# A change to a kernel

A Trainium2 kernel in raw Bass. Each change is traced through the code before it is run; then its result is given, and at the end why.

## The inputs

From the reference program:

~~~python
D_MODEL = 1024
BATCH = 1
SEQ = 512
DEPTH = 2
D_MIX = D_MODEL
SSD_WIDTH = D_MIX // 2
SSD_HEADDIM = 64
SSD_HEADS = SSD_WIDTH // SSD_HEADDIM
SSD_GROUPS = 2
SSD_HEADS_PER_GROUP = SSD_HEADS // SSD_GROUPS
SSD_STATE = 128
SSD_XBC = SSD_WIDTH + 2 * SSD_GROUPS * SSD_STATE
CONV_WIDTH = 4
CHUNK = 128
ATTN_WIDTH = D_MIX - SSD_WIDTH
DIFF_HEAD_DIM = 64
DIFF_HEADS = ATTN_WIDTH // (2 * DIFF_HEAD_DIM)
DIFF_V_DIM = 2 * DIFF_HEAD_DIM
ATTN_QK = DIFF_HEADS * 2 * DIFF_HEAD_DIM
ATTN_V = DIFF_HEADS * DIFF_V_DIM
Q_BLOCK = 128
ROPE_THETA = 10000.0
D_FF = -(-(8 * D_MODEL) // (3 * 256)) * 256
IN_SPLITS = (SSD_WIDTH, SSD_XBC, SSD_HEADS, ATTN_QK, ATTN_QK, ATTN_V)
D_IN_PROJ = SSD_WIDTH + SSD_XBC + SSD_HEADS + 2 * ATTN_QK + ATTN_V
ALPHA = (2 * DEPTH) ** 0.25
BETA = (8 * DEPTH) ** -0.25
N_MOD = 6
EPS = 1e-5
kernel_name = 'hymba_ssd_diffattn_deepnorm_adaln'
_drawn_inputs = setup_inputs
def setup_inputs(seed: int = 0) -> dict:
    key = jax.random.key(seed)
    ks = jax.random.split(key, 22)
    f32 = jnp.float32
    L = DEPTH
    def nrm(k, shape, scale):
        return jax.random.normal(k, shape, f32) * scale
    x = nrm(ks[0], (BATCH, SEQ, D_MODEL), 1.0)
    c = nrm(ks[1], (BATCH, D_MODEL), 1.0)
    w_mod = nrm(ks[2], (L, D_MODEL, N_MOD * D_MODEL), 0.01)
    b_mod = nrm(ks[3], (L, N_MOD * D_MODEL), 0.01)
    w_in = nrm(ks[4], (L, D_MODEL, D_IN_PROJ), D_MODEL ** -0.5)
    conv_w = nrm(ks[5], (L, CONV_WIDTH, SSD_XBC), CONV_WIDTH ** -0.5)
    conv_b = nrm(ks[6], (L, SSD_XBC), 0.02)
    dt0 = jnp.exp(jax.random.uniform(ks[7], (L, SSD_HEADS), f32, math.log(1e-3), math.log(1e-1)))
    dt_bias = dt0 + jnp.log(-jnp.expm1(-dt0))
    a_log = jnp.log(jax.random.uniform(ks[8], (L, SSD_HEADS), f32, 1.0, 16.0))
    d_skip = 1.0 + nrm(ks[9], (L, SSD_HEADS), 0.02)
    ssd_norm_w = 1.0 + nrm(ks[10], (L, SSD_WIDTH), 0.02)
    lam_qk = nrm(ks[11], (L, 4, DIFF_HEAD_DIM), 0.1)
    attn_norm_w = 1.0 + nrm(ks[12], (L, DIFF_V_DIM), 0.02)
    w_out = nrm(ks[13], (L, D_MIX, D_MODEL), BETA * D_MIX ** -0.5)
    ln1_g = 1.0 + nrm(ks[14], (L, D_MODEL), 0.02)
    ln1_b = nrm(ks[15], (L, D_MODEL), 0.02)
    w_gate_up = nrm(ks[16], (L, D_MODEL, 2 * D_FF), D_MODEL ** -0.5)
    w_down = nrm(ks[17], (L, D_FF, D_MODEL), BETA * D_FF ** -0.5)
    ln2_g = 1.0 + nrm(ks[18], (L, D_MODEL), 0.02)
    ln2_b = nrm(ks[19], (L, D_MODEL), 0.02)
    return {'x': x, 'c': c, 'w_mod': w_mod, 'b_mod': b_mod, 'w_in': w_in,
            'conv_w': conv_w, 'conv_b': conv_b, 'dt_bias': dt_bias, 'a_log': a_log,
            'd_skip': d_skip, 'ssd_norm_w': ssd_norm_w, 'lam_qk': lam_qk,
            'attn_norm_w': attn_norm_w, 'w_out': w_out, 'ln1_g': ln1_g, 'ln1_b': ln1_b,
            'w_gate_up': w_gate_up, 'w_down': w_down, 'ln2_g': ln2_g, 'ln2_b': ln2_b}
def setup_inputs(seed=0):
    import zlib
    import numpy as np
    out = dict(_drawn_inputs(seed))
    spreads = {}
    factors = {'b_mod': 3.553, 'conv_b': 5.262, 'd_skip': 8.0, 'ssd_norm_w': 8.0, 'attn_norm_w': 8.0}
    for name, (base, spread) in spreads.items():
        noise = np.random.default_rng([zlib.crc32(name.encode()), seed]).standard_normal(out[name].shape)
        drawn = base * np.exp(spread * noise) if base else spread * noise
        out[name] = __import__('jax').numpy.asarray(drawn.astype(out[name].dtype))
    for name, factor in factors.items():
        out[name] = (out[name] * factor).astype(out[name].dtype)
    return out
~~~

## The kernel

This version passes the check below. Parts that the changes do not touch are left out, as marked.

~~~python
import math
from contextlib import ExitStack
import numpy as np
import concourse.bass as bass
from concourse import mybir
F32 = mybir.dt.float32
F32R = mybir.dt.float32r
BF16 = mybir.dt.bfloat16
ALU = mybir.AluOpType
ACT = mybir.ActivationFunctionType
AXX = mybir.AxisListType.X
P = 128
LAYERS = 2
D = 1024
SEQ = 512
CH = SEQ // P
KD = D // P
HEADS = 8
HDIM = 64
AH = 4
D_FF = 2816
FT = D_FF // P
EPS = 1e-5
# ... lines 24 to 30 left out
MLP_G = FT // 2
U_MLP = 32
U_OUT = 24
U_DOWN = U_MLP + 4 * MLP_G
DOWN_SLABS = FT // 2
# ... lines 36 to 38 left out
MOD_A = [2] * 4 + [1] * 8 + [0] * 17 + [2, 2, 4]
MOD_DOWN = 12
C_BMOD, C_LN1G, C_LN1B, C_LN2G, C_LN2B = 0, 48, 56, 64, 72
C_CONVW, C_CONVB, C_ATTNW, C_DTB, C_ALOG, C_DSKIP = 80, 112, 120, 121, 129, 137
# ... lines 43 to 51 left out
def raw_of(l, u):
    if u >= UNITS:
        return raw_of(l + 1, u - UNITS)
    if l == 0:
# ... lines 56 to 59 left out
        at = front + sum(MOD_A) + U_MLP
# ... lines 61 to 68 left out
def group_of(u):
    if u < U_OUT:
        return u // 4, u % 4, 4
    if u < U_MLP:
        return G_OUT + (u - U_OUT) // 2, (u - U_OUT) % 2, 2
    if u < U_DOWN:
        return G_MLP + (u - U_MLP) // 4, u % 4, 4
    return NG - 2 + (u - U_DOWN) // DOWN_SLABS, (u - U_DOWN) % DOWN_SLABS, DOWN_SLABS
STEP_COUNT = AH * CH + 2
AHEAD_OF_OUT = 9
FIRST_STEP_AT = 39
Z_PAIR = U_OUT - 2
BETWEEN = {17: [("dt", 0)]}
# ... lines 82 to 98 stand in the diff
        base = nc.sbuf_base
        base += -base % 32
        used = [0]
        def place(name, shape, dt, at=None):
            size = int(np.prod(shape[1:])) * (2 if dt == BF16 else 4)
            off = used[0] if at is None else at
            if at is None:
                used[0] += size + (-size) % 32
            return nc.alloc_sbuf_tensor_at(name, shape, dt, offset=base + off)
        KB = 1024
        xr = place("residual", [P, KD, SEQ], F32)
# ... lines 110 to 123 left out
        yt = place("y_tok", [P, CH, SEQ], F32, F0 + 40 * KB)
# ... lines 125 to 138 left out
        ssdw_row = place("ssdw_row", [P, SEQ], F32, F0 + 84 * KB)
# ... lines 140 to 169 left out
        expa = place("expa", [P, LAYERS, HEADS], F32)
        lam = place("lam", [P, LAYERS, 4], F32)
# ... lines 172 to 177 stand in the diff
        assert base + used[0] <= nc.sbuf_usable_end, (used[0], nc.sbuf_usable_end - base)
        ps = ctx.enter_context(nc.psum_tensor("ps", [P, 8, SEQ], F32))
        def sem(name):
            return ctx.enter_context(nc.semaphore(name))
# ... lines 182 to 187 left out
        ssdw_loaded = sem("ssdw_loaded")
# ... lines 189 to 240 left out
        gated = sem("gated")
        gate_sq = sem("gate_sq")
# ... lines 243 to 248 stand in the diff
        qk_done = sem("qk_done")
        nb_ready = sem("nb_ready")
# ... lines 251 to 281 left out
        def wait_loaded(eng, r, it=0, step=0):
            eng.wait_ge(raw_loaded[r % RING], 16 * (r // RING + 1) + (16 * step // RING) * it)
# ... lines 284 to 297 left out
        def _(sp):
# ... lines 299 to 309 left out
            def room(r, it=0, step=0):
                if r >= RING:
                    sp.wait_ge(slab_split, r - RING + 1 + step * it)
# ... lines 313 to 329 left out
            for l in range(LAYERS):
# ... lines 331 to 335 left out
                for u in range(U_MLP):
# ... lines 337 to 340 left out
                    if u == 24:
                        sp.wait_ge(rope_done, 8 * (l + 1))
                        sp.dma_start(ssdw_row[:, :], ssdw[l]).then_inc(ssdw_loaded, 16)
# ... lines 344 to 359 left out
        def _(pe):
            def slab(l, u, act_hi, act_lo, ready, weights_move=False, bank_free=None, it=0, slabs=1):
                g, j, n = group_of(u)
                step = raw_step(l)
                k0 = 4 if g in (G_OUT + 2, G_OUT + 3) else 0
                pe.wait_ge(slab_split, raw_of(l, u + slabs - 1) + 1 + step * it)
# ... lines 366 to 397 left out
            def mod_reduce(i, it=0):
# ... lines 399 to 405 left out
                for j in range(4):
                    last = pe.matmul(ps[:, mod_bank(i), j:j + 1], macc[:, j * P:(j + 1) * P], ones[:, 0:1],
                                     start=True, stop=True)
                last.then_inc(mod_mm, 1)
            def dt_project(l):
                pe.wait_ge(wdt_ready, l + 1)
                for k in range(KD):
                    for i, (w, a) in enumerate([(wdt_hi, h_hi), (wdt_lo, h_hi), (wdt_hi, h_lo)]):
                        last = pe.matmul(ps[0:HEADS, 7, :], w[:, k, :], a[:, k, :], start=(k == 0 and i == 0),
                                         stop=(k == KD - 1 and i == 2))
                last.then_inc(dt_mm, 1)
            def dt_turn(l, _):
                pe.wait_ge(dt_copied, l + 1)
                for c in range(CH):
                    last = pe.transpose(ps[:, 7, c * HEADS:(c + 1) * HEADS], dtF[0:HEADS, c * P:(c + 1) * P],
                                        ident[0:HEADS, 0:HEADS])
                last.then_inc(dt_turned, 1)
# ... lines 423 to 426 left out
            def ssd_first(l, c):
# ... lines 428 to 440 left out
                for b in range(2):
# ... lines 442 to 444 left out
                    for e in range(4):
                        col = c * HEADS + 4 * b + e
                        last = pe.matmul(bank[:, e, :], dts[:, DAA, col:col + 1].to_broadcast([P, P]), tri,
                                         start=False, stop=(e == 3), skip_group_check=True)
                last.then_inc(ssd_p1, 1)
            def ssd_second(l, c):
# ... lines 451 to 456 left out
                if c > 0:
                    for g in range(2):
                        gd = slice(g * 256, (g + 1) * 256)
                        pe.matmul(ps[:, 5, gd], bcF[:, 2 + g, tok], state[:, gd], start=True, stop=True)
                pe.wait_ge(tok_copied, CH * l + c + 1)
                for g in range(2):
                    gd = slice(g * 256, (g + 1) * 256)
                    last = pe.matmul(ps[:, 6, gd], b_tok[:, c, g * P:(g + 1) * P], xdec[:, gd], start=True, stop=True)
                last.then_inc(ssd_p2, 1)
            def qk(l, t):
                i, h = divmod(t, AH)
                if t < AH:
                    pe.wait_ge(rope_done, 8 * l + AH + h + 1)
                    pe.wait_ge(kpad_ready, AH * l + h + 1)
                if t == 0:
                    pe.wait_ge(ssd_d2, CH * (l + 1))
                else:
                    pe.wait_ge(exp_done, 16 * l + t)
                n = (i + 1) * P
                for m in range(2):
                    pe.matmul(ps[:, 4 + m, 0:n], q[:, h, i * P:(i + 1) * P], kpad[:, m, h, 0:n], start=True, stop=False,
                              skip_group_check=True)
                    last = pe.matmul(ps[:, 4 + m, i * P:n], maskb[:, :], identb[:, :], start=False, stop=True,
                                     skip_group_check=True)
                last.then_inc(qk_done, 1)
            def turn_w(l, t):
# ... lines 483 to 488 left out
                for j in range(t // AH + 1):
                    last = pe.transpose(ps[:, 6, j * P:(j + 1) * P], prob[:, t % 2, 0, j * P:(j + 1) * P], ident)
                last.then_inc(wt_mm, 1)
            def pv(l, t):
# ... lines 493 to 499 left out
                for j in range(i + 1):
                    last = pe.matmul(ps[:, 7, h * P:(h + 1) * P], wT[:, t % 2, j, :], v[:, j, h * P:(h + 1) * P],
                                     start=(j == 0), stop=(j == i))
                last.then_inc(pv_done, 1)
            def turn_o(l, i):
                pe.wait_ge(o_scaled, CH * l + i + 1)
                pe.wait_ge(wt_ready, 16 * l + min(4 * i + 5, 16))
                for h in range(AH):
                    last = pe.transpose(ps[:, 6, h * P:(h + 1) * P], o_tok[:, h * P:(h + 1) * P], ident)
                last.then_inc(tro_mm, 1)
            def step_a(l, t):
                if t < 16:
                    qk(l, t)
                if 1 <= t <= 16:
                    turn_w(l, t - 1)
            def step_b(l, t):
                if t >= 5 and t % 4 == 1:
                    turn_o(l, (t - 5) // 4)
                if 1 <= t <= 16:
                    pv(l, t - 1)
# ... lines 520 to 525 stand in the diff
            def ln_sums(n):
                for i, (src, done) in enumerate(((s1, ln_s1), (s2, ln_s2))):
                    pe.wait_ge(done, (KD - 1) * (n + 1))
                    for c in range(CH):
                        last = pe.matmul(ps[:, 4, 4 * i + c:4 * i + c + 1], src[:, c * P:(c + 1) * P], meancol[:, :],
                                         start=True, stop=True)
                last.then_inc(ln_stats, 1)
            def ln_spread(n):
                for i in range(2):
                    pe.wait_ge(ln_diag, 2 * n + i + 1)
                    pe.matmul(ps[:, 5 + i, :], ones, diag[:, i, :, :], start=True, stop=True).then_inc(ln_rows, 1)
# ... lines 537 to 543 stand in the diff
            for l in range(LAYERS):
                def h_tile(k, e=2 * l):
# ... lines 546 to 562 left out
                }
                for u in range(U_MLP):
# ... lines 565 to 572 stand in the diff
                        step_b(l, STEP_COUNT - 1)
                    if l == 0:
# ... lines 575 to 577 left out
                    if u - 1 in (Z_PAIR, U_OUT + 4, U_OUT + 6):
                        continue
                    if u < U_OUT:
# ... lines 581 to 618 left out
        def _(act):
            chained = [0]
            def chain(ins):
                chained[0] += 1
                ins.then_inc(act_chain, 1)
                act.wait_ge(act_chain, chained[0])
            def hi(l, u, it=0):
                if UNITS * l + u >= LAYERS * UNITS:
                    return
                s = UNITS * l + u
                r = raw_of(l, u)
                wait_loaded(act, r, it, raw_step(l))
                wait_used(act, s - RING, it)
                act.activation(w_hi[:, s % RING, :, :], raw[:, r % RING, :, :], ACT.Copy).then_inc(hi_ready, 1)
            def affine(e, k):
# ... lines 634 to 643 left out
                act.activation(h32[:, k % 2, :], xr[:, k, :], ACT.Identity, bias=vecs[:, VB, k:k + 1],
                               scale=vecs[:, VG, k:k + 1]).then_inc(h32_ready, 1)
                act.wait_ge(h32_ready, 8 * e + k + 1)
                act.activation(h_hi[:, k, :], h32[:, k % 2, :], ACT.Copy).then_inc(h_hi_ready, 1)
            def conv_evac(l, t):
# ... lines 649 to 653 left out
                act.activation(dst, ps[:, t % 4, :], ACT.Identity, bias=prm[:, l, C_CONVB + t:C_CONVB + t + 1],
                               scale=prm[:, l, C_CONVW + 4 * t + 3:C_CONVW + 4 * t + 4]).then_inc(conv_raw, 1)
# ... lines 656 to 661 left out
            def qk_evac(l, t):
                act.wait_ge(bank_done, 4 * (NG * l + 2 + t // 4) + t % 4 + 1)
                dst = q[:, t, :] if t < 4 else kpad[:, 0, t - 4, :]
                act.activation(dst, ps[:, t % 4, :], ACT.Copy).then_inc(qk_raw, 1)
            def z_tanhs(l, c):
                act.wait_ge(bank_done, 4 * (NG * l + 5) + c + 1)
                act.activation(zs[:, c, :], ps[:, c, :], ACT.Tanh, scale=0.5).then_inc(z_tanh, 1)
            def gate_squares(l, c):
# ... lines 670 to 676 stand in the diff
                act.activation(xs_tok[:, c, :], ps[:, 6, :], ACT.Copy)
                act.activation(b_tok[:, c, :], ps[:, 7, 256:512], ACT.Copy).then_inc(tok_copied, 1)
                if c:
                    act.wait_ge(m_ready, CH * l + c)
                for hh in range(HEADS):
                    col = c * HEADS + hh
                    last = act.activation(lm[:, hh, :], ps[:, 4 + hh // 4, (hh % 4) * P:(hh % 4 + 1) * P], ACT.Exp,
                                          bias=dts[:, DN, col:col + 1])
                last.then_inc(l_ready, 1)
            def exps(l, t):
# ... lines 687 to 691 left out
                for m in range(2):
                    last = act.activation(prob[:, t % 2, m, 0:n], ps[:, 4 + m, 0:n], ACT.Exp,
                                          bias=att[:, 0, 2 * h + m:2 * h + m + 1], scale=0.125,
                                          accum_out=att[:, 1, 2 * h + m:2 * h + m + 1])
                last.then_inc(exp_done, 1)
            def wt_copy(l, t):
# ... lines 698 to 701 left out
                act.activation(wT[:, t % 2, 0:n, :], ps[:, 6, 0:n * P].rearrange("p (j t) -> p j t", j=n), ACT.Copy)\
                   .then_inc(wt_ready, 1)
            def o_squares(l, i):
                act.wait_ge(pv_done, 16 * l + 4 * i + 4)
                for h in range(AH):
# ... lines 707 to 713 stand in the diff
            def yo_high(l, i):
                act.wait_ge(tro_mm, CH * l + i + 1)
                act.activation(y_hi[:, 4:8, i * P:(i + 1) * P], ps[:, 6, :].rearrange("p (h t) -> p h t", h=4),
                               ACT.Copy, scale=awc[:, l:l + 1]).then_inc(yo_hi, 1)
            def o_root(l, t):
                root(att_v, CH * l + (t - 4) // 4 + 1, att_y0, 4)
            def step(l, t):
                if 1 <= t <= 16:
                    wt_copy(l, t - 1)
                if t < 16:
                    exps(l, t)
                if t >= 4 and t % 4 == 0:
                    o_squares(l, (t - 4) // 4)
                    if t != AHEAD_OF_OUT - 1:
                        o_root(l, t)
                if t >= 5 and t % 4 == 1:
                    yo_high(l, (t - 5) // 4)
            def squares(n, m):
                act.wait_ge(ln_r, 8 * n + m + 1)
                if m >= 2:
                    act.wait_ge(ln_s2, 7 * n + max(m - 2, 1))
                act.activation(sq[:, m % 2, :], xr[:, m, :], ACT.Square).then_inc(ln_sq, 1)
            def ln_head(n):
                root(ln_v, n + 1, ln_y0, 4)
            def mlp_evac(l, it, last=False):
                for j in range(2):
                    act.wait_ge(bank_done, 4 * (NG * l + G_MLP) + j + 1 + 4 * it)
                    act.activation(sq[:, j, :], ps[:, j, :], ACT.Tanh, scale=0.5).then_inc(mlp_th, 1)
                for j in range(2):
                    act.wait_ge(mlp_f, FT * l + j + 1 + 2 * it)
                    act.activation(f_hi[:, bass.ds(2 * it + j, 1), :], h32[:, j:j + 1, :], ACT.Copy).then_inc(f_hi_ready, 1)
# ... lines 745 to 753 left out
            for l in range(LAYERS):
                last = act.activation(expa[:, l, :], prm[:, l, C_ALOG:C_ALOG + HEADS], ACT.Exp)
# ... lines 756 to 762 left out
            for l in range(LAYERS):
                for u in range(U_MLP):
# ... lines 765 to 770 left out
                    if u == 20:
                        for c in range(CH):
                            act.wait_ge(bank_done, 4 * (NG * l + 4) + c + 1)
# ... lines 774 to 780 stand in the diff
                        affine(2 * l, 2 * u + 3)
                    if u == 0:
                        act.wait_ge(wdt_loaded, 16 * (l + 1))
                        act.activation(wdt_hi[:, :, :], wdt_raw[:, :, :], ACT.Copy).then_inc(wdt_hi_ready, 1)
                    if u == 4:
                        act.wait_ge(dt_mm, l + 1)
                        act.activation(dtF[0:HEADS, :], ps[0:HEADS, 7, :], ACT.Copy).then_inc(dt_copied, 1)
                        act.preload_act_table_set("natural_log_exp_and_others")
                        act.wait_ge(dt_abs, l + 1)
                        act.activation(dts[:, DE, :], dts[:, DA, :], ACT.Exp, scale=-1.0).then_inc(dt_exp, 1)
# ... lines 791 to 795 left out
                    if u == 7:
                        act.wait_ge(cs_ready, l + 1)
                        act.activation(dts[:, DEA, :], dts[:, DCS, :], ACT.Exp)
                        act.activation(dts[:, DDEC, :], dts[:, DDEC, :], ACT.Exp)
# ... lines 800 to 808 stand in the diff
                                           ACT.Copy).then_inc(ys_hi, 1)
                    for what, t in between(u):
                        if what == "first":
# ... lines 812 to 830 stand in the diff
                ln_head(2 * l)
                act.preload_act_table_set("exp_and_others")
                affine(2 * l + 1, 0)
                affine(2 * l + 1, 1)
                for j in range(4):
                    hi(l, U_MLP + j + 3)
# ... lines 837 to 839 left out
                with act.Fori(1, MLP_G) as g:
                    mlp_evac(l, g - 1)
                    for j in range(4):
                        hi(l, U_MLP + j + 3, it=g)
                for u in range(U_DOWN, UNITS):
# ... lines 845 to 855 stand in the diff
                ln_head(2 * l + 1)
                if l + 1 < LAYERS:
# ... lines 858 to 861 left out
        def _(pool):
# ... lines 863 to 877 left out
            def skip_term(l, c):
                pool.wait_ge(tok_copied, CH * l + c + 1)
                d = prm[:, l, C_DSKIP:C_DSKIP + HEADS].unsqueeze(2).to_broadcast([P, HEADS, HDIM])
                pool.tensor_tensor(yt[:, c, :].rearrange("p (h d) -> p h d", h=HEADS),
# ... lines 882 to 887 stand in the diff
                    pool.tensor_tensor(s2[:, :], sq[:, 0, :], sq[:, 1, :], ALU.add).then_inc(ln_s2, 1)
                elif m > 1:
                    pool.wait_ge(ln_s2, 7 * n + m - 1)
                    pool.tensor_tensor(s2[:, :], s2[:, :], sq[:, m % 2, :], ALU.add).then_inc(ln_s2, 1)
            def next_residual(e, k):
                pool.wait_ge(h_hi_ready, 8 * e + k + 1)
                if e == 0:
                    pool.tensor_scalar(xr[:, k, :], xr[:, k, :], ALPHA, 0.0, ALU.mult, ALU.add).then_inc(xa_ready, 1)
                else:
                    pool.tensor_scalar(xr[:, k, :], xr[:, k, :], vecs[:, VAG, k:k + 1], vecs[:, VAB, k:k + 1],
                                       ALU.mult, ALU.add).then_inc(xa_ready, 1)
            for k in range(KD):
                next_residual(0, k)
            for l in range(LAYERS):
# ... lines 902 to 913 left out
                skip_term(l, 3)
# ... lines 915 to 920 stand in the diff
                    next_residual(2 * l + 1, k)
# ... lines 922 to 927 left out
        def _(dve):
            chained = [0]
            def chain(ins, loop=0):
                chained[0] += 1
                ins.then_inc(dve_chain, 1)
                dve.wait_ge(dve_chain, chained[0] + loop)
            def split(l, u, it=0):
                if UNITS * l + u >= LAYERS * UNITS:
                    return
                s = UNITS * l + u
                r = raw_of(l, u)
                dve.wait_ge(hi_ready, s + 1 + 4 * it)
                dve.tensor_tensor(w_lo[:, s % RING, :, :], raw[:, r % RING, :, :], w_hi[:, s % RING, :, :].bitcast(F32),
                                  ALU.subtract).then_inc(slab_split, 1)
            def fold_mod(i, j, it=0, loop=0, at=0):
                if i < MOD_FRONT:
                    r = 4 * i + j
                elif i < 10:
                    r = at
                else:
                    r = raw_of(0, U_MLP + 4 * (i - 10) + j) + 1
                step = 8
                wait_loaded(dve, r, it, step)
                if j == 0:
                    if i:
                        dve.wait_ge(mod_mm, i + it)
                    chain(dve.tensor_scalar(macc[:, :], raw[:, r % RING, 0, :], cvec[:, 0:1], None, ALU.mult), loop)
                else:
                    dve.wait_ge(slab_split, r + step * it)
                    chain(dve.scalar_tensor_tensor(macc[:, :], raw[:, r % RING, 0, :], cvec[:, 2 * j:2 * j + 1], macc[:, :],
                                                   ALU.mult, ALU.add), loop)
                dve.scalar_tensor_tensor(macc[:, :], raw[:, r % RING, 1, :], cvec[:, 2 * j + 1:2 * j + 2], macc[:, :],
                                         ALU.mult, ALU.add).then_inc(slab_split, 1)
            def mod_bias(i, it=0):
                lb, blk = mod_block(i)
                dve.wait_ge(mod_mm, i + 1 + it)
                dst = modc[:, lb, bass.ds(4 * it + 4 * blk, 4)]
                bias = prm[:, lb, bass.ds(4 * it + 4 * blk, 4)]
                dve.tensor_tensor(dst, ps[:, mod_bank(i), 0:4], bias, ALU.add).then_inc(mod_col, 1)
            def mod_in_a(u):
                for i, j, r in mod_behind(u):
                    fold_mod(i, j, at=r)
                    if j == 1 and i not in (MOD_FRONT, 8):
                        mod_bias(i - 1)
            def h_low(e, k):
                dve.wait_ge(h_hi_ready, 8 * e + k + 1)
                dve.tensor_tensor(h_lo[:, k, :], h32[:, k % 2, :], h_hi[:, k, :].bitcast(F32), ALU.subtract)\
                   .then_inc(h_ready, 1)
            def gate_vector(n, gate):
                if n:
                    dve.wait_ge(xa_ready, 8 * (n + 1))
                chain(dve.tensor_scalar(vecs[:, VGP, :], gate, 1.0, None, ALU.add))
            def vectors(e):
                n = e - 1
                m = modc
                if n % 2 == 0:
                    l = n // 2
                    gate, sc, sh = m[:, l, 16:24], m[:, l, 32:40], m[:, l, 24:32]
                    g, b = prm[:, l, C_LN1G:C_LN1G + KD], prm[:, l, C_LN1B:C_LN1B + KD]
                else:
                    l = n // 2
                    dve.wait_ge(mod_col, 24)
                    gate = m[:, l, 40:48]
                    g, b = prm[:, l, C_LN2G:C_LN2G + KD], prm[:, l, C_LN2B:C_LN2B + KD]
                    if l + 1 < LAYERS:
                        sc, sh = m[:, l + 1, 8:16], m[:, l + 1, 0:8]
                if n % 2:
                    gate_vector(n, gate)
                else:
                    dve.wait_ge(mod_col, 10)
                if n == 2 * LAYERS - 1:
                    return
                chain(dve.tensor_scalar(vecs[:, VS, :], sc, 1.0, None, ALU.add))
                dve.tensor_scalar(vecs[:, VAG, :], g, ALPHA, None, ALU.mult)
                dve.tensor_scalar(vecs[:, VAB, :], b, ALPHA, None, ALU.mult)
                dve.tensor_tensor(vecs[:, VG, :], g, vecs[:, VS, :], ALU.mult)
                chain(dve.tensor_tensor(vecs[:, VB, :], b, vecs[:, VS, :], ALU.mult))
                dve.tensor_tensor(vecs[:, VB, :], vecs[:, VB, :], sh, ALU.add).then_inc(vec_ready, 1)
            def residual(n, m):
                l, w = divmod(n, 2)
                g = NG * l + (G_OUT + 2 if w == 0 else NG - 2) + m // 4
                dve.wait_ge(xa_ready, 8 * n + m + 1)
                dve.wait_ge(bank_done, 4 * g + m % 4 + 1)
                if w == 0 and m == 0:
                    dve.wait_ge(out_half, 8 * (l + 1))
                dve.scalar_tensor_tensor(xr[:, m, :], ps[:, m % 4, :], vecs[:, VGP, m:m + 1], xr[:, m, :], ALU.mult, ALU.add)\
                   .then_inc(ln_r, 1)
                dve.wait_ge(ln_r, 8 * n + m + 1)
                if m == 1:
                    dve.tensor_tensor(s1[:, :], xr[:, 0, :], xr[:, 1, :], ALU.add).then_inc(ln_s1, 1)
                elif m > 1:
                    dve.wait_ge(ln_s1, 7 * n + m - 1)
                    dve.tensor_tensor(s1[:, :], s1[:, :], xr[:, m, :], ALU.add).then_inc(ln_s1, 1)
            def last_square(n):
                dve.wait_ge(ln_sq, 8 * (n + 1))
                dve.wait_ge(ln_s2, 7 * n + KD - 2)
                dve.tensor_tensor(s2[:, :], s2[:, :], sq[:, (KD - 1) % 2, :], ALU.add).then_inc(ln_s2, 1)
            def residual_ssd(l, m):
                dve.wait_ge(xa_ready, 16 * l + m + 1)
                dve.wait_ge(bank_done, 4 * (NG * l + G_OUT + m // 4) + m % 4 + 1)
                dve.scalar_tensor_tensor(xr[:, m, :], ps[:, m % 4, :], vecs[:, VGP, m:m + 1], xr[:, m, :], ALU.mult, ALU.add)\
                   .then_inc(out_half, 1)
            def gate(l, c):
                dve.wait_ge(z_tanh, CH * l + c + 1)
# ... lines 1032 to 1043 stand in the diff
                chain(dve.tensor_copy(st, ps[:, 4, 0:8]))
                chain(dve.tensor_tensor(nrm[:, 3, 0:4], st[:, 0:4], st[:, 0:4], ALU.mult))
                dve.scalar_tensor_tensor(nrm[:, 0, 0:4], st[:, 4:8], EPS, nrm[:, 3, 0:4], ALU.add, ALU.subtract)\
                   .then_inc(ln_v, 1)
                dve.wait_ge(ln_y0, n + 1)
                newton(4)
                y = nrm[:, 3, 0:4]
# ... lines 1051 to 1053 left out
                chain(dve.scalar_tensor_tensor(nrm[:, 5, 0:4], st[:, 0:4], -1.0, y, ALU.mult, ALU.mult))
                dve.tensor_tensor(diag[:, 1, :, :], eye, nrm[:, 5, 0:4].unsqueeze(2).to_broadcast([P, CH, P]), ALU.mult)\
                   .then_inc(ln_diag, 1)
            def ln_tiles(n, ks):
                for k in ks:
                    dve.wait_ge(ln_rows, 2 * (n + 1))
                    chain(dve.tensor_tensor(xr[:, k, :], xr[:, k, :], ps[:, 5, :], ALU.mult))
                    dve.tensor_tensor(xr[:, k, :], xr[:, k, :], ps[:, 6, :], ALU.add).then_inc(ln_t, 1)
# ... lines 1062 to 1064 left out
            def conv(l, t):
# ... lines 1066 to 1070 left out
                for i in (2, 1, 0):
                    ins = dve.scalar_tensor_tensor(dst, conv_in[:, t, i:i + SEQ], w[:, i:i + 1], dst, ALU.mult, ALU.add)
# ... lines 1073 to 1075 left out
            def conv_end(l, t):
                dve.wait_ge(conv_tanh, 8 * l + t + 1)
                dst = xsF[:, t, :] if t < 4 else bcF[:, t - 4, :]
                dve.scalar_tensor_tensor(dst, conv_th[:, t % 2, :], 1.0, dst, ALU.add, ALU.mult).then_inc(conv_out, 1)
# ... lines 1080 to 1086 left out
            def dt_second(l):
                dve.wait_ge(dt_exp, l + 1)
                dve.tensor_scalar(dts[:, DW, :], dts[:, DE, :], 1.0, None, ALU.add).then_inc(dt_w, 1)
# ... lines 1090 to 1109 left out
            def ssd_mid(l, c):
# ... lines 1111 to 1119 left out
                for g in range(2):
                    cb = ps[:, 7, g * P:(g + 1) * P].unsqueeze(1).to_broadcast([P, 4, P])
                    last = dve.tensor_tensor(mm[:, 4 * g:4 * g + 4, :], lm[:, 4 * g:4 * g + 4, :], cb, ALU.mult)
                last.then_inc(m_ready, 1)
            def ssd_end(l, c):
# ... lines 1125 to 1131 left out
                if c:
                    chain(dve.tensor_tensor(heads(state[:, :]), heads(state[:, :]), per_head(dts[:, DTOT, cs]), ALU.mult))
                    dve.tensor_tensor(yt[:, c, :], yt[:, c, :], off, ALU.add)
                    dve.tensor_tensor(state[:, :], state[:, :], ps[:, 6, :], ALU.add).then_inc(ssd_d2, 1)
# ... lines 1136 to 1138 left out
            def rope_tile(l, t):
# ... lines 1140 to 1146 left out
                if t < 4:
                    dve.tensor_tensor(x, x, r, ALU.add).then_inc(rope_done, 1)
                else:
                    h = t - 4
                    dve.tensor_tensor(kpad[0:64, 0, h, :], x[0:64, :], r[0:64, :], ALU.add)
                    dve.tensor_tensor(kpad[64:128, 1, h, :], x[64:128, :], r[64:128, :], ALU.add).then_inc(rope_done, 1)
# ... lines 1153 to 1158 left out
            def combine(l, t):
# ... lines 1160 to 1167 left out
                dve.scalar_tensor_tensor(p0, p1, rs[:, 1:2], p0, ALU.mult, ALU.add).then_inc(w_ready, 1)
            def o_out(l, i):
# ... lines 1170 to 1174 left out
                dve.tensor_scalar(nrm[:, 0, 0:4], ssq[:, 0:4], 1.0 / P, EPS, ALU.mult, ALU.add).then_inc(att_v, 1)
            def o_scale(l, i):
                dve.wait_ge(att_y0, CH * l + i + 1)
                newton(4)
                o3 = o_tok[:, :].rearrange("p (h d) -> p h d", h=AH)
                dve.tensor_tensor(o3, o3, nrm[:, 3, 0:4].unsqueeze(2).to_broadcast([P, AH, P]), ALU.mult)\
                   .then_inc(o_scaled, 1)
            def yo_low(l, i):
                tok = slice(i * P, (i + 1) * P)
                dve.wait_ge(yo_hi, CH * l + i + 1)
# ... lines 1185 to 1203 stand in the diff
                    dve.scalar_tensor_tensor(sq[:, j, :], sq[:, j, :], 1.0, ps[:, j, :], ALU.add, ALU.mult).then_inc(mlp_a, 1)
                for j in range(2):
# ... lines 1206 to 1224 left out
            for l in range(LAYERS):
                last = dve.tensor_reduce(lam[:, l, 0:2], lamp[:, l, :, :], AXX, ALU.add)
            last.then_inc(lam_sums, 1)
# ... lines 1228 to 1236 left out
            for i in range(MOD_FRONT):
                for j in range(4):
                    if i or j:
                        fold_mod(i, j)
                mod_bias(i)
            dve.wait_ge(mod_col, MOD_FRONT)
            dve.tensor_scalar(vecs[:, VG, :], modc[:, 0, 8:16], 1.0, None, ALU.add)
            dve.tensor_copy(vecs[:, VB, :], modc[:, 0, 0:8]).then_inc(vec_ready, 1)
            for u in range(3):
                split(0, u)
                mod_in_a(u)
            h_low(0, 0)
            h_low(0, 1)
# ... lines 1250 to 1256 stand in the diff
                        if U_MLP <= u + 3 < U_MLP + 2:
                            fold_mod(10, u + 3 - U_MLP)
                    for i in (7, 9):
                        if u == MOD_LAST[i][0] - 1 and l == 0:
                            mod_bias(i)
                    if u < 3:
                        if l:
# ... lines 1264 to 1277 left out
                    if 5 <= u <= 12:
                        conv_end(l, u - 5)
# ... lines 1280 to 1298 stand in the diff
                            dve.tensor_tensor(y_lo[:, 0:4, tok], ps[:, c, :].rearrange("p (h t) -> p h t", h=4),
                                              y_hi[:, 0:4, tok].bitcast(F32), ALU.subtract).then_inc(ys_ready, 1)
                    for what, t in between(u):
                        if what == "first":
                            ssd_mid(l, t)
                        elif what == "second":
# ... lines 1305 to 1314 stand in the diff
                        if l == 0:
# ... lines 1316 to 1323 stand in the diff
                last_square(2 * l)
                split(l, U_MLP + 2)
                if l == 0:
                    fold_mod(10, 2)
                ln_scale(2 * l)
                ln_tiles(2 * l, [0, 1])
                def mlp_mod(j, it, loop):
                    if l:
                        return
                    fold_mod(10, (j + 3) % 4, it=it if j == 0 else it + 1, loop=loop)
                    if j == 2:
                        mod_bias(10, it)
# ... lines 1336 to 1344 left out
                with dve.Fori(1, MLP_G) as g:
                    loop = (g - 1) * (4 if l == 0 else 0)
                    mlp_end(l, g - 1)
                    for j in range(4):
                        split(l, U_MLP + j + 3, it=g)
# ... lines 1350 to 1352 left out
                    chained[0] = before + 4 * (MLP_G - 1)
                for u in range(U_DOWN, UNITS):
# ... lines 1355 to 1370 stand in the diff
                split(l, UNITS - 1 + 3)
                ln_scale(2 * l + 1)
                if l + 1 < LAYERS:
                    ln_tiles(2 * l + 1, [0, 1])
                else:
                    ln_tiles(2 * l + 1, range(KD))
                    dve.wait_ge(ln_t, 8 * 2 * LAYERS)
                    for k in range(KD):
                        dve.tensor_scalar(xr[:, k, :], xr[:, k, :], prm[:, l, C_LN2G + k:C_LN2G + k + 1],
                                          prm[:, l, C_LN2B + k:C_LN2B + k + 1], ALU.mult, ALU.add).then_inc(out_tile, 1)
# ... lines 1381 to 1431 left out
~~~

## The check

Each version is built for the chip and then run in the instruction-level simulator with its race detector on. The run must end, and the outputs must be finite and agree with the reference within bounds. A version can fail by a data race, a semaphore race, a deadlock, NaN or inf, wrong values, a read of memory that it has not written, or a refusal by the build. The simulator fills memory that was never written with NaN and refuses most reads of bytes that still belong to an earlier tile.

## Change 1, to the kernel above

~~~diff
--- before.py
+++ after.py
@@ -82,17 +82,26 @@
 for c in range(CH):
     BETWEEN[2 * (26 + 3 * c) + 1] = [("first", c)]
     BETWEEN[2 * (28 + 3 * c) + 1] = [("second", c)]
-for t in range(STEP_COUNT):
-    at = FIRST_STEP_AT + t - (t > AHEAD_OF_OUT)
-    if t != AHEAD_OF_OUT:
-        BETWEEN.setdefault(2 * at + 1, []).append(("step_a", t))
-        if t not in (AHEAD_OF_OUT - 1, STEP_COUNT - 1):
-            BETWEEN.setdefault(2 * at + 2, []).append(("step_b", t))
+for t in range(AHEAD_OF_OUT):
+    BETWEEN.setdefault(2 * (FIRST_STEP_AT + t) + 1, []).append(("step_a", t))
+    if t < AHEAD_OF_OUT - 1:
+        BETWEEN.setdefault(2 * (FIRST_STEP_AT + t) + 2, []).append(("step_b", t))
 for c in range(CH):
-    BETWEEN[4 * Z_PAIR + 2 * c + 1].append(("z", c))
+    BETWEEN[4 * Z_PAIR + 2 * c + 1].insert(0, ("z", c))
+BETWEEN[4 * U_OUT] = [("turn_w", AHEAD_OF_OUT - 1)]
+BETWEEN[4 * U_OUT + 1] = [("step_b", AHEAD_OF_OUT)]
+for t in range(AHEAD_OF_OUT + 1, STEP_COUNT - 1):
+    at = 4 * U_OUT + 2 * (t - AHEAD_OF_OUT)
+    BETWEEN[at] = [("step_a", t)]
+    BETWEEN[at + 1] = [("step_b", t)]
 ROPE_AT = {13: [0, 1], 14: [2], 15: [3], 16: [4], 17: [5], 18: [6], 19: [7]}
 def between(u):
     return [x for i in range(4) for x in BETWEEN.get(4 * u + i, [])]
+def hi_first(u):
+    return u < FIRST_STEP_AT // 2 + 1 or U_OUT + 4 <= u < U_MLP - 1
+def split_behind(u):
+    items = [x for x in between(u) if x[0] in ("step_a", "turn_w")]
+    return items[-1] if u == U_OUT - 1 else items[0]
 def kernel_body(nc, xT, ccol, w_mod, w_in, w_out, w_gu, w_down, par, ssdw, lamqk, wdt, consts, rope, outT):
     ctx = ExitStack()
     with ctx:
@@ -172,6 +181,7 @@
         awc = place("attn_w", [P, LAYERS], F32)
         att = place("att_small", [P, 4, 2 * AH], F32)
         nrm = place("norm_small", [P, 6, 8], F32)
+        nrs = place("norm_ssd_small", [P, 6, 8], F32)
         ssq = place("ssq", [P, 8], F32)
         vecs = place("ln_vecs", [P, 6, KD], F32)
         (VGP, VS, VG, VB, VAG, VAB) = range(6)
@@ -243,6 +253,9 @@
         ssd_v = sem("ssd_v")
         ssd_y0 = sem("ssd_y0")
         ys_scaled = sem("ys_scaled")
+        ys_scaled_act = sem("ys_scaled_act")
+        ys_weighted = sem("ys_weighted")
+        ssd_rstd = sem("ssd_rstd")
         trs_mm = sem("trs_mm")
         ys_hi = sem("ys_hi")
         ys_ready = sem("ys_ready")
@@ -520,6 +533,7 @@
             def turn_ys(l):
                 for c in range(CH):
                     pe.wait_ge(ys_scaled, CH * l + c + 1)
+                    pe.wait_ge(ys_scaled_act, CH * l + c + 1)
                     for j in range(4):
                         last = pe.transpose(ps[:, c, j * P:(j + 1) * P], yt[:, c, j * P:(j + 1) * P], ident)
                     last.then_inc(trs_mm, 1)
@@ -537,7 +551,7 @@
             def between_matmuls(l, u, quarter):
                 for what, t in BETWEEN.get(4 * u + quarter, []) if u < U_MLP else []:
                     {"dt": dt_turn, "first": ssd_first, "second": ssd_second, "step_a": step_a, "step_b": step_b,
-                     "z": lambda l, c: None}[what](l, t)
+                     "turn_w": turn_w, "z": lambda l, c: None}[what](l, t)
             pe.wait_ge(consts_ready, 1)
             for i in range(MOD_FRONT):
                 mod_reduce(i)
@@ -565,8 +579,7 @@
                     g = group_of(u)[0]
                     if u == U_OUT:
                         step_b(l, AHEAD_OF_OUT - 1)
-                        step_a(l, AHEAD_OF_OUT)
-                        step_b(l, AHEAD_OF_OUT)
+                        qk(l, AHEAD_OF_OUT)
                         turn_ys(l)
                     pair = u in (Z_PAIR, U_OUT + 4, U_OUT + 6)
                     if u == U_OUT + 4:
@@ -670,7 +683,7 @@
                 act.wait_ge(gated, CH * l + c + 1)
                 for g in range(2):
                     last = act.activation(zs[:, c, g * 256:(g + 1) * 256], yt[:, c, g * 256:(g + 1) * 256], ACT.Square,
-                                          accum_out=nrm[:, 5, 2 * c + g:2 * c + g + 1])
+                                          accum_out=nrs[:, 5, 2 * c + g:2 * c + g + 1])
                 last.then_inc(gate_sq, 1)
             def ssd_act(l, c):
                 act.wait_ge(ssd_p1, CH * l + c + 1)
@@ -707,7 +720,7 @@
                     last = act.activation(junk[:, h * P:(h + 1) * P], ps[:, 7, h * P:(h + 1) * P], ACT.Square,
                                           accum_out=ssq[:, h:h + 1])
                 last.then_inc(o_sq, 1)
-            def root(v_sem, value, y_sem, n):
+            def root(v_sem, value, y_sem, n, nrm=nrm):
                 act.wait_ge(v_sem, value)
                 chain(act.activation(nrm[:, 1, 0:n], nrm[:, 0, 0:n], ACT.Ln))
                 act.activation(nrm[:, 2, 0:n], nrm[:, 1, 0:n], ACT.Exp, scale=-0.5).then_inc(y_sem, 1)
@@ -774,7 +787,10 @@
                             act.activation(v[:, c, :], ps[:, c, :], ACT.Copy).then_inc(v_ready, 1)
                     if u == 19:
                         act.preload_act_table_set("natural_log_exp_and_others")
-                    if u not in (U_OUT - 1, U_MLP - 1):
+                    if u == 29:
+                        for m in range(4):
+                            squares(2 * l, m)
+                    if hi_first(u):
                         hi(l, u + 3)
                     if u < 3:
                         affine(2 * l, 2 * u + 2)
@@ -800,9 +816,13 @@
                         act.activation(dts[:, DTOT, :], ps[:, 7, 64:96], ACT.Exp).then_inc(cs_exp, 1)
                     if u == U_OUT:
                         act.preload_act_table_set("natural_log_exp_and_others")
+                        root(ssd_v, l + 1, ssd_y0, 8, nrs)
                         o_root(l, AHEAD_OF_OUT - 1)
-                        step(l, AHEAD_OF_OUT)
-                        root(ssd_v, l + 1, ssd_y0, 8)
+                        act.wait_ge(ssd_rstd, l + 1)
+                        for c in range(CH):
+                            act.wait_ge(ys_weighted, CH * l + c + 1)
+                            act.activation(yt[:, c, 256:512], yt[:, c, 256:512], ACT.Copy, scale=nrs[:, 3, 2 * c + 1:2 * c + 2])\
+                               .then_inc(ys_scaled_act, 1)
                         for c in range(CH):
                             act.wait_ge(trs_mm, CH * l + c + 1)
                             act.activation(y_hi[:, 0:4, c * P:(c + 1) * P], ps[:, c, :].rearrange("p (h t) -> p h t", h=4),
@@ -812,19 +832,20 @@
                             ssd_act(l, t)
                         elif what == "step_a":
                             step(l, t)
+                        elif what == "turn_w":
+                            step(l, t + 1)
                         elif what == "z":
                             z_tanhs(l, t)
                             if t:
                                 gate_squares(l, t - 1)
                             if t == CH - 1:
                                 gate_squares(l, t)
-                    if u == U_OUT - 1:
-                        hi(l, u + 3)
+                        if not hi_first(u) and u < U_MLP - 1 and (what, t) == split_behind(u):
+                            hi(l, u + 3)
+                    if u == U_OUT + 3:
+                        step(l, STEP_COUNT - 1)
                     if u == Z_PAIR - 1:
                         act.preload_act_table_set("exp_and_others")
-                    if u == 30:
-                        for m in range(4):
-                            squares(2 * l, m)
                 for m in range(4, 8):
                     squares(2 * l, m)
                 hi(l, U_MLP + 2)
@@ -845,11 +866,11 @@
                     if u == U_DOWN:
                         mlp_evac(l, MLP_G - 1)
                         act.preload_act_table_set("natural_log_exp_and_others")
+                    if u == U_DOWN + DOWN_SLABS - 1:
+                        for m in range(4):
+                            squares(2 * l + 1, m)
                     if u < UNITS - 1:
                         hi(l, u + 3)
-                    if u == U_DOWN + DOWN_SLABS:
-                        for m in range(4):
-                            squares(2 * l + 1, m)
                 for m in range(4, 8):
                     squares(2 * l + 1, m)
                 hi(l, UNITS - 1 + 3)
@@ -882,6 +903,11 @@
                                    xs_tok[:, c, :].rearrange("p (h d) -> p h d", h=HEADS), d, ALU.mult)\
                     .then_inc(skip_ready, 1)
                 pool.wait_ge(skip_ready, CH * l + c + 1)
+            def weigh(l, c):
+                if c == 0:
+                    pool.wait_ge(ssdw_loaded, 16 * (l + 1))
+                pool.wait_ge(gate_sq, CH * l + c + 1)
+                pool.tensor_tensor(yt[:, c, :], yt[:, c, :], ssdw_row[:, :], ALU.mult).then_inc(ys_weighted, 1)
             def sum_squares(n, m):
                 pool.wait_ge(ln_sq, 8 * n + m + 1)
                 if m == 1:
@@ -915,6 +941,8 @@
                 rotate(l, 7)
                 for h in range(1, AH):
                     pad(l, h)
+                for c in range(CH):
+                    weigh(l, c)
                 for m in range(KD - 1):
                     sum_squares(2 * l, m)
                 for k in range(KD):
@@ -969,6 +997,12 @@
                     fold_mod(i, j, at=r)
                     if j == 1 and i not in (MOD_FRONT, 8):
                         mod_bias(i - 1)
+            def split_with_mod(l, u):
+                split(l, u)
+                if l == 0:
+                    mod_in_a(u)
+                    if u >= U_MLP:
+                        fold_mod(10, u - U_MLP)
             def h_low(e, k):
                 dve.wait_ge(h_hi_ready, 8 * e + k + 1)
                 dve.tensor_tensor(h_lo[:, k, :], h32[:, k % 2, :], h_hi[:, k, :].bitcast(F32), ALU.subtract)\
@@ -1032,12 +1066,17 @@
                 dve.scalar_tensor_tensor(zs[:, c, :], zs[:, c, :], 1.0, ps[:, c, :], ALU.add, ALU.mult).then_inc(z_ready, 1)
                 dve.wait_ge(z_ready, CH * l + c + 1)
                 dve.scalar_tensor_tensor(yt[:, c, :], yt[:, c, :], 0.5, zs[:, c, :], ALU.mult, ALU.mult).then_inc(gated, 1)
-            def newton(w):
+            def newton(w, nrm=nrm, done=None, value=0):
                 v0, y0, a = nrm[:, 0, 0:w], nrm[:, 2, 0:w], nrm[:, 3, 0:w]
                 chain(dve.tensor_tensor(a, y0, y0, ALU.mult))
                 chain(dve.tensor_tensor(a, a, v0, ALU.mult))
                 chain(dve.tensor_scalar(a, a, -0.5, 1.5, ALU.mult, ALU.add))
-                chain(dve.tensor_tensor(a, a, y0, ALU.mult))
+                last = dve.tensor_tensor(a, a, y0, ALU.mult)
+                if done is None:
+                    chain(last)
+                else:
+                    last.then_inc(done, 1)
+                    dve.wait_ge(done, value)
             def ln_scale(n):
                 dve.wait_ge(ln_stats, n + 1)
                 st = nrm[:, 4, :]
@@ -1185,19 +1224,24 @@
                 dve.scalar_tensor_tensor(y_lo[:, 4:8, tok], ps[:, 6, :].rearrange("p (h t) -> p h t", h=4), awc[:, l:l + 1],
                                          y_hi[:, 4:8, tok].bitcast(F32), ALU.mult, ALU.subtract).then_inc(yo_ready, 1)
             def step(l, t):
+                last = t == STEP_COUNT - 1
                 if 1 <= t <= 16:
                     combine(l, t - 1)
+                if last:
+                    residual_ssd(l, 4)
                 if t >= 5 and t % 4 == 1:
                     o_scale(l, (t - 5) // 4)
+                if last:
+                    residual_ssd(l, 5)
                 if t < 16:
                     biggest(l, t)
                 if t >= 4 and t % 4 == 0:
                     o_out(l, (t - 4) // 4)
-                if t in (STEP_COUNT - 5, STEP_COUNT - 1):
-                    for m in range(4):
-                        residual_ssd(l, m if t == STEP_COUNT - 5 else 4 + m)
                 if t >= 5 and t % 4 == 1:
                     yo_low(l, (t - 5) // 4)
+                if last:
+                    residual_ssd(l, 6)
+                    residual_ssd(l, 7)
             def mlp_end(l, it):
                 for j in range(2):
                     dve.wait_ge(mlp_th, FT * l + j + 1 + 2 * it)
@@ -1250,12 +1294,11 @@
             for l in range(LAYERS):
                 e = 2 * l
                 for u in range(U_MLP):
-                    if u not in (U_OUT - 1, U_MLP - 1):
-                        split(l, u + 3)
-                    if l == 0:
-                        mod_in_a(u + 3)
-                        if U_MLP <= u + 3 < U_MLP + 2:
-                            fold_mod(10, u + 3 - U_MLP)
+                    if u == 29:
+                        for m in range(4):
+                            residual(2 * l, m)
+                    if hi_first(u):
+                        split_with_mod(l, u + 3)
                     for i in (7, 9):
                         if u == MOD_LAST[i][0] - 1 and l == 0:
                             mod_bias(i)
@@ -1280,19 +1323,14 @@
                     if u == 7:
                         sums(l)
                     if u == U_OUT:
-                        step(l, AHEAD_OF_OUT)
                         dve.wait_ge(gate_sq, CH * (l + 1))
-                        dve.tensor_scalar(nrm[:, 0, :], nrm[:, 5, :], 1.0 / 256, EPS, ALU.mult, ALU.add).then_inc(ssd_v, 1)
+                        dve.tensor_scalar(nrs[:, 0, :], nrs[:, 5, :], 1.0 / 256, EPS, ALU.mult, ALU.add).then_inc(ssd_v, 1)
                         dve.wait_ge(ssd_y0, l + 1)
-                        newton(8)
-                        dve.wait_ge(ssdw_loaded, 16 * (l + 1))
+                        newton(8, nrs, ssd_rstd, l + 1)
                         for c in range(CH):
-                            for g in range(2):
-                                gd = slice(g * 256, (g + 1) * 256)
-                                last = dve.scalar_tensor_tensor(yt[:, c, gd], yt[:, c, gd],
-                                                                nrm[:, 3, 2 * c + g:2 * c + g + 1],
-                                                                ssdw_row[:, gd], ALU.mult, ALU.mult)
-                            last.then_inc(ys_scaled, 1)
+                            dve.wait_ge(ys_weighted, CH * l + c + 1)
+                            dve.tensor_scalar(yt[:, c, 0:256], yt[:, c, 0:256], nrs[:, 3, 2 * c:2 * c + 1], None, ALU.mult)\
+                               .then_inc(ys_scaled, 1)
                         for c in range(CH):
                             tok = slice(c * P, (c + 1) * P)
                             dve.wait_ge(ys_hi, CH * l + c + 1)
@@ -1305,10 +1343,17 @@
                             ssd_end(l, t)
                         elif what == "step_a":
                             step(l, t)
+                        elif what == "turn_w":
+                            step(l, t + 1)
                         elif what == "z":
                             gate(l, t)
-                    if u == U_OUT - 1:
-                        split(l, u + 3)
+                        if not hi_first(u) and u < U_MLP - 1 and (what, t) == split_behind(u):
+                            split_with_mod(l, u + 3)
+                    if u == U_OUT + 1:
+                        for m in range(4):
+                            residual_ssd(l, m)
+                    if u == U_OUT + 3:
+                        step(l, STEP_COUNT - 1)
                     for t in ROPE_AT.get(u, []):
                         rope_tile(l, t)
                     if u == U_OUT:
@@ -1316,8 +1361,6 @@
                             dve.wait_ge(mod_col, 6)
                         gate_vector(2 * l, modc[:, l, 16:24])
                     if u == 30:
-                        for m in range(4):
-                            residual(2 * l, m)
                         vectors(2 * l + 1)
                 for m in range(4, 8):
                     residual(2 * l, m)
@@ -1355,16 +1398,18 @@
                     i = u - U_DOWN
                     if i == 0:
                         mlp_end(l, MLP_G - 1)
+                    if l == 0 and i == 10:
+                        mod_bias(23)
+                    if i == DOWN_SLABS - 1:
+                        vectors(2 * l + 2)
+                        for m in range(4):
+                            residual(2 * l + 1, m)
                     if i < 2 * DOWN_SLABS - 1:
                         split(l, u + 3)
                     if l == 0 and i + 3 < MOD_DOWN:
                         fold_mod(21 + (i + 3) // 4, (i + 3) % 4)
-                    if l == 0 and i in (2, 6, 10):
+                    if l == 0 and i in (2, 6):
                         mod_bias(21 + (i - 2) // 4)
-                    if i == 11:
-                        vectors(2 * l + 2)
-                        for m in range(4):
-                            residual(2 * l + 1, m)
                 for m in range(4, 8):
                     residual(2 * l + 1, m)
                 last_square(2 * l + 1)
~~~

### Trace

1. Hunks in order.
- Schedule: `BETWEEN` rebuilt around index 96, `z` put in front of `step_a`, new `hi_first` and `split_behind`.
- New SBUF `nrs`, [P,6,8] F32, 192 bytes.
- New semaphores `ys_scaled_act`, `ys_weighted`, `ssd_rstd`.
- PE: `turn_ys` waits twice; `turn_w` becomes an item; `qk(l, 9)` stands before `turn_ys`, `turn_w(8)` after it.
- ACT: `gate_squares` accumulates into `nrs` row 5; `root` takes a buffer; `squares` 0 to 3 move to u=29 and u=86; ACT scales columns 256:512 of `yt`.
- Pool: `weigh` multiplies `yt` by `ssdw_row`.
- DVE: `split_with_mod`, `newton` with a done semaphore, columns 0:256 scaled, `residual_ssd`, `residual`, `vectors` and `mod_bias(23)` moved.

2. Schedule by hand. Steps 0 to 8 stand at 79, 81, ..., 95, and `step_b` 0 to 7 at 80 to 94. Index 96 is `turn_w` 8, 97 is `step_b` 9, 98 and 99 are step 10, and 110 and 111 are step 16. `step_a(17)` is empty on PE, and `step_b(l, STEP_COUNT - 1)` remains under u=28. ACT and DVE run `step(17)` at u=27. Steps 0 to 17 each occur once on every engine; ACT and DVE step 9 comes from `step(l, t + 1)` under `turn_w`. Nothing is lost.

3. Slab order. `hi_first` is true for u<20 and u=28, 29, 30. The rest below 31 is 20 to 27, and each has a match: u=20 step 1, 21 step 3, 22 step 5, 23 step 8 (`items[-1]`), 24 `turn_w` 8, 25 step 11, 26 step 13, 27 step 15. So slabs 23 to 30 are prepared once, in order. u=31 had no split before, and `MOD_A` has 32 entries, so the old `mod_in_a(34)` had no entry of its own. `fold_mod(10, 0)` and `(10, 1)` fall at u=29 and 30 as before.

4. Can a delayed `hi` close a cycle? `wait_used(act, s - RING, it)` needs RING. The loop uses static slots over 4 slabs per trip, so RING must divide 4. Three slabs are prepared ahead, which leaves 4. At u=22, `hi(25)` then needs slab 21 used, which precedes the pair. At u=23, `hi(26)` needs 22, inside the pair, and it waits until after step 8, the pair's last item. At u=29, `hi(32)` needs 28, and the `squares` before it already wait for that pair's banks. PE's pair 22/23 needs split 23, made at u=20 after step 1. It closes.

5. `z` before `step_a`. DVE at u=22 runs `gate(0)` and then `step(5)` with `combine(4)`; PE's `step_a(5)` contains `turn_w(4)`, whose producer is `combine(4)`. If PE met index 89 before finishing bank 0, `gate(0)` would wait for `z_tanh`, that for `bank_done`, and PE for `combine(4)`: a cycle. The pair's loop is left out. The indices 4·22+2c+1 are the second of two slots per bank, which fits a call after bank c's last matmul, but no printed line proves it. This remains open.

6. u=24 across engines. PE: `step_b(8)` issues `pv(7)`; `qk(9)` waits `exp_done` 16l+9, given by `exps(8)` at u=23. `turn_ys` then waits for scaling. DVE: step 8's `o_out(1)` needs `o_squares(1)`, which needs `pv_done` 16l+8, already issued by PE. DVE then increments `ssd_v`; ACT's `root` increments `ssd_y0`; `newton(8, nrs, ssd_rstd, l + 1)` finishes. No link needs PE past `turn_ys`. ACT drains `trs_mm` into `y_hi`, DVE makes `y_lo`, slab 24 starts, and `turn_w(8)` receives `combine(8)` from DVE's step 9. `turn_o(1)` waits `o_scaled` and `wt_ready` 16l+9, both in step 9; `yo_low(1)` then follows. It advances.

7. `qk(9)` writes banks 4 and 5, `turn_ys` banks 0 to 3, `turn_w` bank 6. `exp_done` orders `qk(9)` after the last ACT read of banks 4 and 5. The Trainium skill makes a same-bank access by two engines an error, but here the banks differ or waits separate them.

8. `yt`. `gate` writes and increments `gated`; ACT squares it and increments `gate_sq`; Pool waits `gate_sq` CH*l+c+1 and `ssdw_loaded` 16(l+1), multiplies, and increments `ys_weighted`. DVE and ACT each wait that value, then write disjoint halves, and PE waits both counters. All operands are SBUF, so Pool can reach them. Scalars `nrs[:, 3, 2c]` and `2c+1` are F32 [P,1]. The old formula multiplied by the same rstd and weight, so values agree apart from rounding. ACT's read of row 3 is ordered by `ssd_rstd`.

9. `nrs` rows. Row 5 gets all eight columns before `gate_sq` reaches 4(l+1). DVE writes row 0; ACT writes 1 and 2; DVE writes 3. Row 4 is unread. The second layer's writes follow the first layer's reads through `ssd_v`, `ssd_y0` and the `ys_hi` chain. `nrm` now belongs to attention and LN at this point: row 0 from `o_out(1)` survives until `o_root`, and `newton(4)` follows in step 9. The changed order of the two roots is harmless.

10. `newton` drops a `chain` in the done form. `last.then_inc(done, 1)` with `dve.wait_ge(done, value)` supplies the completion wait the skill demands for a same-engine read after write. `chained` is untouched, so later counts agree.

11. `residual_ssd` 0 to 3 at u=25 follow step 12, whose `o_out(2)` needs `pv(11)` from `step_b(12)` at index 103. PE reaches slab 26 only after issuing it. `VGP` was written at u=24. Tiles 4 and 5 surround `o_scale(3)`, 6 and 7 follow `yo_low(3)`; `turn_o(3)` at PE u=28 needs only `o_scaled`. `out_half` still climbs by 8.

12. u=29. `residual` 0 to 3 waits for pair 28/29, whose slab 29 was split at u=26; `yo_low(3)` precedes. `squares` m=2 and 3 need `ln_s2` 7n+1, which Pool gives after `weigh`. In `weigh` Pool waits for nothing later than u=24, where the sync queue loads `ssdw_row`. `vectors` at u=30 for even n leaves `VGP` alone.

13. u=86, i=10. Group NG-2 ends at slab 86, split at u=83. `mod_bias(23)` precedes `vectors(2l+2)`, which waits `mod_col` 24. Folds of 23 end at i=8. The place of `mod_reduce(23)` is left out, but in the old order too `vectors` preceded the residuals that free the banks for slab 87. Splits 87 and 88 are done at i=8 and 9, so residuals before split 89 starve nothing. Only `hi(89)` follows ACT's squares.

14. ACT tables: Tanh in u=22 and 23 falls after the `exp_and_others` load at u=21, and `o_root(8)` is kept until the log set is loaded at u=24. Three semaphores and 192 bytes are small; the total cannot be formed.

15. Weighing: no fault is established. The riskiest new access is Pool's in-place write of `yt`, closed by `gate_sq` before it and `ys_weighted` after it. The remaining risk is a deadlock from step 5, which rests on the unseen pair loop. The forecast is a pass.

Verdict before the run: it passes the check (chance of passing: 80 in 100).

### Result

The version passed the check.

## Why change 1 passed

A near version deadlocked:

~~~text
DeadlockException: Deadlock detected!
simulate(): machine quiescent with 17 timeline(s) still parked — deadlock:
  core 0 I-1681: parked on SemWait { wait: SyncWait { sync_type: semaphore, id: 177, ant_name: Some("w_ready"), wait_mode: sem_ge_imm, wait_value: Some(13), wait_reg: None }, receive_overhead_ns: 12 }
  core 0 I-248: parked on SemWait { wait: SyncWait { sync_type: semaphore, id: 111, ant_name: Some("slab_split"), wait_mode: sem_ge_imm, wait_value: Some(63), wait_reg: None }, receive_overhead_ns: 0 }
[cut]
~~~

From that version to this one:

~~~diff
--- before.py
+++ after.py
@@ -998,4 +998,10 @@
                     if j == 1 and i not in (MOD_FRONT, 8):
                         mod_bias(i - 1)
+            def split_with_mod(l, u):
+                split(l, u)
+                if l == 0:
+                    mod_in_a(u)
+                    if u >= U_MLP:
+                        fold_mod(10, u - U_MLP)
             def h_low(e, k):
                 dve.wait_ge(h_hi_ready, 8 * e + k + 1)
@@ -1293,9 +1299,5 @@
                             residual(2 * l, m)
                     if hi_first(u):
-                        split(l, u + 3)
-                    if l == 0:
-                        mod_in_a(u + 3)
-                        if U_MLP <= u + 3 < U_MLP + 2:
-                            fold_mod(10, u + 3 - U_MLP)
+                        split_with_mod(l, u + 3)
                     for i in (7, 9):
                         if u == MOD_LAST[i][0] - 1 and l == 0:
@@ -1347,5 +1349,5 @@
                             gate(l, t)
                         if not hi_first(u) and u < U_MLP - 1 and (what, t) == split_behind(u):
-                            split(l, u + 3)
+                            split_with_mod(l, u + 3)
                     if u == U_OUT + 1:
                         for m in range(4):
~~~

The riskiest place is the order in which DVE counts `slab_split`. That semaphore is a single count: `split` adds one, and `fold_mod` adds one per folded slab and, for j above 0, first waits `dve.wait_ge(slab_split, r + step * it)` with its position in the raw sequence. PE waits `raw_of(...) + 1`. So splits and folds must be issued in raw order.

The change puts the split of slabs 23 to 30 behind a step; slab 26 already stood behind its steps. `split_with_mod` keeps each slab's folds directly behind its split, at both call sites.

In the near version only `split(l, u + 3)` moved, while `mod_in_a(u + 3)` stayed at the top of the u iteration. For u from 20 to 27 in layer 0, any fold due behind slab u+3 then came before that slab's split. A fold with j above 0 would wait for a count that only the later split supplies, on the same DVE queue. The message fits: one instruction is parked on `slab_split` at 63, another on `w_ready` at 13, which `combine` on DVE increments. In layer 0 the `combine` that brings `w_ready` to 13 belongs to step 13, at u=26, so a DVE stopped at the top of u=26 by the folds of slab 29 never reaches it. If `MOD_A` lists the folds behind each slab, 29 and 30 are the only delayed slabs that have any. The message names no engines and the listing is cut, and `room` on the sync queue also waits on `slab_split`, so the parked `slab_split` line need not be the fold itself. The rule comes from the code.

On a chip. No chip run of this version is shown, and a pass in the simulator leaves that open.

The trace in hindsight. The forecast was right, but the trace did not test the point that the near version broke. Steps 3 and 4 followed slab order and ring room; no step checked that folds stay behind their split in the `slab_split` count.

Step 3 says `MOD_A` "has 32 entries, so the old `mod_in_a(34)` had no entry of its own". The count, 4+8+17+3 = 32, is right; the inference rests on `mod_behind`, which is left out.

Step 4 inferred from the static slots that RING divides 4; its value is not printed. Step 5 left the pair loop open and step 13 the place of `mod_reduce(23)`; the pass settles that neither deadlocks in the simulator. Step 11 is wrong that `turn_o(3)` needs only `o_scaled`: the printed `turn_o` also waits `wt_ready` at 16l+16, which ACT's step 16 gives, so its conclusion holds.

To carry over. When a change delays an operation that increments a shared cumulative semaphore, check that every other increment of that semaphore on the same queue, and every wait on its absolute value, still comes in the counted order.
